# A change to a kernel

A Trainium2 kernel in raw Bass. Each change is traced through the code before it is run; then its result is given, and at the end why.

## The inputs

From the reference program:

~~~python
D_MODEL = 2048
BATCH = 1
SEQ = 256
DEPTH = 2
N_EVEN = (DEPTH + 1) // 2
N_ODD = DEPTH // 2
A_HEAD_DIM = 64
A_HEADS = D_MODEL // 128
A_KV_HEADS = A_HEADS // 8
A_WIDTH = A_HEADS * A_HEAD_DIM
A_KV_WIDTH = A_KV_HEADS * A_HEAD_DIM
WINDOW = 128
A_BLOCK = 128
ROPE_THETA = 10000.0
B_HEAD_DIM = 128
B_HEADS = (D_MODEL // 2) // B_HEAD_DIM
B_WIDTH = B_HEADS * B_HEAD_DIM
B_CHUNK = 16
LB_FLOOR = 1e-30
C_HEAD_DIM = 128
C_HEADS = D_MODEL // C_HEAD_DIM
C_WIDTH = C_HEADS * C_HEAD_DIM
C_BLOCK = 128
EVEN_SPLITS = [A_WIDTH, A_KV_WIDTH, A_KV_WIDTH, A_WIDTH, B_WIDTH, B_WIDTH, B_WIDTH, B_WIDTH]
EVEN_IN = sum(EVEN_SPLITS)
EVEN_MIX = A_WIDTH + B_WIDTH
ODD_IN = 4 * C_WIDTH
EPS = 1e-6
DEPTH_2 = 1
CHUNK = 64
MIX_WIDTH = D_MODEL
SSD_HEAD_DIM = 64
SSD_INNER = MIX_WIDTH // 2
SSD_HEADS = SSD_INNER // SSD_HEAD_DIM
SSD_GROUPS = 2
SSD_STATE = 128
SSD_CONV = 4
SSD_CONV_DIM = SSD_INNER + 2 * SSD_GROUPS * SSD_STATE
FOX_HEAD_DIM = 64
Q_BLOCK = 128
PEER_HEADS = 8
def setup_inputs(seed=0):
    out = dict(first_inputs(seed))
    for name, value in second_inputs(seed + 1).items():
        if name != "x":
            out[name + "_2"] = value
    return out
def setup_inputs(seed=0):
    import zlib
    import numpy as np
    out = dict(_drawn_inputs(seed))
    spreads = {}
    factors = {'q_norm_a': 8.0,
     'k_norm_a': 8.0,
     'sinks_a': 27.459,
     'g_norm_b': 3.469,
     'ln_odd': 2.881,
     'conv_b_2': 2.722,
     'ssd_norm_w_2': 18.788,
     'ln2_w_2': 16.911,
     'lnf_w_2': 7.884,
     'ln1_w_2': 4.268}
    for name, (base, spread) in spreads.items():
        noise = np.random.default_rng([zlib.crc32(name.encode()), seed]).standard_normal(out[name].shape)
        drawn = base * np.exp(spread * noise) if base else spread * noise
        out[name] = __import__('jax').numpy.asarray(drawn.astype(out[name].dtype))
    for name, factor in factors.items():
        out[name] = (out[name] * factor).astype(out[name].dtype)
    return out
~~~

## The kernel

This version passes the check below. Parts that the changes do not touch are left out, as marked.

~~~python
from contextlib import ExitStack
import numpy as np
import concourse.bass as bass
from concourse import mybir
F32 = mybir.dt.float32
F32R = mybir.dt.float32r
U32 = mybir.dt.uint32
BF16 = mybir.dt.bfloat16
ALU = mybir.AluOpType
ACT = mybir.ActivationFunctionType
AX = mybir.AxisListType
P = 128
T = 256
MT = T // P
D = 2048
KT = D // P
NW = 512
# ... lines 18 to 20 left out
A_HEADS, A_KV, A_HD = 16, 2, 64
B_HEADS, B_HD = 8, 128
C_HEADS, C_HD = 16, 128
S_HEADS, S_HD, S_STATE = 16, 64, 128
F_HEADS, F_HD = 16, 64
LEVELS = 7
PE_HEADS, PE_KEYS, PE_TOP = 8, 128, 16
PICKS = PE_HEADS * PE_TOP
# ... lines 29 to 36 left out
V_LN = 0
# ... lines 38 to 43 left out
V_COLS = V_CW + 48
def runs():
    out = []
    base = 0
    for phase, rs in (
# ... lines 49 to 51 left out
        ("even_out", [("w_out_even", 0, 512, 4, "res", 0)]),
        ("odd_in", [("w_in_odd", 0, 512, 4, "scaled", 0), ("w_in_odd", 2048, 512, 4, "chan", 4),
                    ("w_in_odd", 4096, 512, 4, "tok", 8), ("w_in_odd", 6144, 512, 4, "silu", 12)]),
        ("odd_out", [("w_out_odd", 0, 512, 4, "res", 0)]),
        ("two_in", [("w_in_2", 2576, 512, 2, "eighth", 5), ("w_in_2", 5648, 16, 1, "gate", 1),
                    ("w_in_2", 3600, 512, 2, "chan", 7), ("w_in_2", 4624, 512, 2, "tok", 9),
# ... lines 58 to 74 stand in the diff
TWO_TILE = last_tile("odd_out") + 1
ODD_TILE = last_tile("even_out") + 1
# ... lines 77 to 88 left out
def step_at(place, first, every, steps):
    k, r = divmod(place - first, every)
    return k if r == 0 and 0 <= k < steps else None
# ... lines 92 to 111 left out
def two_blocks(nc, a, out):
    ctx = ExitStack()
    with ctx:
        def sb(name, shape, dt=F32):
            return ctx.enter_context(nc.sbuf_tensor(name, shape, dt))
        def sem(name):
            return ctx.enter_context(nc.semaphore(name))
        with ExitStack() as layers:
            def layer_sb(name, shape, dt=F32):
                return layers.enter_context(nc.sbuf_tensor(name, shape, dt))
            HH = layer_sb("HH", [P, KT, T], F32R)
            HL = layer_sb("HL", [P, KT, T], F32R)
            WH = layer_sb("WH", [P, 8, NW], F32R)
            WL = layer_sb("WL", [P, 8, NW], F32R)
            RAW = layer_sb("RAW", [P, 4, 2048])
        UROW = sb("UROW", [P, ROWS_EACH, D])
        VROW = sb("VROW", [P, ROWS_EACH, D])
        XR = sb("XR", [P, MT, D])
        BIG = sb("BIG", [P, 16, 1024])
        WORK = sb("WORK", [P, 4096])
        YB = sb("YB", [P, 2, T])
        ID = sb("ID", [P, P])
        LE = sb("LE", [P, P])
        GT = sb("GT", [P, P])
        ONES = sb("ONES", [P, P])
        NTRI = sb("NTRI", [P, P])
        NONES = sb("NONES", [P, P])
        AMASK = sb("AMASK", [P, 384])
        FMASK = sb("FMASK", [P, 384])
        COLS = sb("COLS", [P, V_COLS])
        ROPE = sb("ROPE", [P, 2, MT, 32])
# ... lines 143 to 154 stand in the diff
            b_vec b_e b_lsg b_kin b_x b_logf b_ml b_lt b_lf b_es b_ex b_qe b_ke b_att b_am b_sum b_cross b_cx b_kx b_lev b_ov
            b_sq b_ss b_rs
            c_mask c_z c_exp c_sp c_e c_min c_w c_pv c_out
            s_dt s_e s_a s_conv s_xbc s_xt s_xd s_cb s_cbm s_ag s_seg s_ex s_l s_y s_yg s_sq s_ss s_lnrs s_rs
            k_in k_t k_c q_s q_sc tk_iota tk_idx tk_e tk_g ln_in
# ... lines 160 to 175 left out
        B_TMP = [YB[:, 0, :], YB[:, 1, :], BIG[:, 2, 256:512], BIG[:, 2, 768:1024]]
# ... lines 177 to 180 left out
        B_EX = [WORK[:, 0:1024], BIG[:, 3, :]]
        B_KE = [WORK[:, 2048:3072], BIG[:, 4, :]]
        S_SQ = [BIG[:, 7, :], BIG[:, 8, :]]
# ... lines 184 to 194 left out
        def chan(tile0, kt):
# ... lines 196 to 199 left out
        DIAG = WORK[:, 3328:3840].rearrange("p (b t) -> p b t", b=4)
        IOTA = WORK[:, 3840:3968]
        GATE = WORK[:, 1024:1280]
        TT = banks[:, 4 * 512:8 * 512]
# ... lines 204 to 209 stand in the diff
            def load_tile(r, i, parity, first):
                t = r["base"] + i
                w = a[r["w"]]
                src = w.rearrange("(k p) n -> p k n", p=P)
                for j in range(4):
                    if r["base"] > 0 or not first:
                        sp.wait_ge(s["wl_done"], 8 * (t - 1) + 2 * (j + 1))
                    dst = RAW[:, j, :].rearrange("p (k n) -> p k n", k=4)[:, :, 0:r["width"]]
                    c = bass.ds(r["c0"] + i * r["width"], r["width"])
                    sp.dma_start(dst, src[:, 4 * j:4 * j + 4, c]).then_inc(s[f"w_full{j}"], 16)
            for m in range(MT):
                sp.dma_start(XR[:, m, :], a["x"][0].rearrange("(m p) d -> p m d", p=P)[:, m, :]).then_inc(s["x_in"], 16)
            for ph in PHASES:
                over_tiles(sp, ph, load_tile)
            sp.wait_ge(s["wl_done"], 8 * N_TILES)
            keys = RAW[:, 0, :].rearrange("p (h f d) -> p h f d", h=PE_HEADS, f=2)
            for f, name in enumerate(("peer_k1_2", "peer_k2_2")):
                sp.dma_start(keys[:, :, f, :], a[name].rearrange("h n d -> n h d")).then_inc(s["k_in"], 16)
            sp.dma_start(LN2, a["ln2_w_2"].partition_broadcast(P)).then_inc(s["ln_in"], 16)
            sp.wait_ge(s["q_sc"], 8)
# ... lines 230 to 236 stand in the diff
        N_CONST = 9
        N_VEC = 12
        @block.gpsimd
        def _(pool):
# ... lines 241 to 266 left out
            pool.sem_inc(s["masks"], 1)
# ... lines 268 to 295 left out
            pool.sem_inc(s["masks"], 1)
# ... lines 297 to 351 left out
            for n in range(N_PICKS + V_LAG):
# ... lines 353 to 362 left out
                if n >= V_LAG:
# ... lines 364 to 367 left out
                    pool.indirect_dma_start(
                        VROW[:, v % ROWS_EACH, :], None, a["peer_v_2"],
                        bass.IndirectOffsetOnAxis(ap=PICK[:, m, pick:pick + 1], axis=0))\
                        .then_inc(s[f"v_row{v % ROWS_EACH}"], 16)
        @block.scalar
        def _(act):
            ch = Chain(act, s["act_chain"])
            link = ch.link
# ... lines 376 to 400 stand in the diff
                w = r["width"]
                for sub in range(8):
                    beside(8 * t + sub)
                    if sub == 4:
                        if not first:
                            leave(r, i - 1, 1 - parity, t - 1)
# ... lines 407 to 410 left out
                    if r["base"] > 0 or not first or sub >= 4:
                        act.wait_ge(s["ws_used"], 8 * t + (sub - 3))
                    raw = RAW[:, sub // 2, :].rearrange("p (k n) -> p k n", k=4)
                    k0 = 2 * (sub % 2)
                    sl = 2 * (sub % 4)
                    act.activation(WH[:, sl:sl + 2, 0:w], raw[:, k0:k0 + 2, 0:w], ACT.Copy)\
                        .then_inc(s["wh_done"], 1)
                if isinstance(i, int) and i == r["n"] - 1:
# ... lines 419 to 442 stand in the diff
                        act.activation(HH[:, kt, :], bank[4 + g % 4][:, kk * T:(kk + 1) * T], ACT.Copy,
                                       scale=COLS[:, V_LN + 16 * n + kt:V_LN + 16 * n + kt + 1])\
                            .then_inc(s["n_h"], 1)
            def y_high(c, kt=None):
                act.wait_ge(s["y_ready"], c + 1)
                act.activation(HH[:, c % 16 if kt is None else kt, :], YB[:, c % 2, :], ACT.Copy).then_inc(s["y_h"], 1)
            def y_high_eight(c, kt, tiles):
                act.wait_ge(s["y_ready"], c + 8)
                act.activation(HH[:, kt:kt + 8, :], tiles.rearrange("p a (b t) -> p (a b) t", t=T), ACT.Copy)\
                    .then_inc(s["y_h"], 8)
            big_scratch = BIG[:, 4:6, :].rearrange("p a b -> p (a b)")
            qT = WORK[:, 0:2048].rearrange("p (k t) -> p k t", k=8)
            kT = WORK[:, 2048:2560].rearrange("p (k t) -> p k t", k=2)
            def a_copy(g):
                act.wait_ge(s["qk_t"], g + 1)
                dst = qT[:, 2 * g:2 * g + 2, :] if g < 4 else kT[:, :, :]
# ... lines 459 to 510 left out
                    act.wait_ge(s["tile_free"], 8 + c)
# ... lines 512 to 527 left out
            def square_chunk(n, j):
                for m in range(MT):
                    act.activation(B_SQUARES, XR[:, m, j * NW:(j + 1) * NW], ACT.Square,
                                   accum_out=SM[:, 132 + 4 * m + j:133 + 4 * m + j]).then_inc(s["n_sq"], 1)
                    act.wait_ge(s["n_sq"], 8 * (n - 1) + 2 * j + m + 1)
# ... lines 533 to 544 left out
            def beside(place):
                if place == B_TURN + 2:
                    log_decays(0)
                i = step_at(place, B_BOUNDS + 1, 2, 2)
                if i is not None:
                    bounds_step(i)
# ... lines 551 to 564 stand in the diff
                if place == A_PREPARE + 4:
                    st = SM[:, 96:132]
                    act.wait_ge(s["aq_ready"], 1)
                    link(act.activation(st, st, ACT.Ln, bias=SM[:, 22:23], scale=1.0 / A_HD))
                    link(act.activation(st, st, ACT.Exp, scale=-0.5))
# ... lines 570 to 587 left out
                g = step_at(place, S_CONV + 5, 4, 3)
                if g is not None:
                    act.wait_ge(s["s_conv"], 4 * (g + 1))
                    act.activation(XBC[:, g * 1024:(g + 1) * 1024], XBC[:, g * 1024:(g + 1) * 1024], ACT.Silu)\
# ... lines 592 to 599 stand in the diff
            act.wait_ge(s["cols_set"], 1)
            norm_high(0)
            phase("even_in")
            def decays(u):
                act.wait_ge(s["b_es"], u + 1)
                if u == 1:
                    act.wait_ge(s["y_l"], 8)
# ... lines 607 to 610 left out
                for b in range(2):
                    ins = act.activation(B_EX[u % 2][:, 512 * b:512 * (b + 1)], bank[b][:, :], ACT.Exp)
                ins.then_inc(s["b_ex"], 1)
# ... lines 614 to 624 left out
            for i in range(2 * B_HEADS + 6):
# ... lines 626 to 631 left out
                if i >= 2 and i % 2 == 0 and i - 2 < 2 * B_HEADS:
# ... lines 633 to 636 left out
                    act.activation(CX, bank[6][:, 0:P], ACT.Copy).then_inc(s["b_cx"], 1)
                if i >= 7 and i % 2 == 1:
                    y_high(8 + (i - 7) // 2)
                if i >= 4 and i % 2 == 0 and i < 2 * B_HEADS + 4:
                    head_square((i - 4) // 2)
# ... lines 642 to 659 stand in the diff
            acol = SM[:, 64:96].rearrange("p (m h) -> p m h", m=2)
            act.wait_ge(s["masks"], 2)
            act.wait_ge(s["s_a"], 1)
            def after(h):
# ... lines 664 to 668 left out
                act.activation(g[:, 256:384], GT[:, :], ACT.Copy, scale=acol[:, 1, h:h + 1]).then_inc(s["s_ag"], 1)
# ... lines 670 to 690 left out
            for g in range(2):
                act.wait_ge(s["s_lnrs"], g + 1)
                act.activation(S_RS[g], S_RS[g], ACT.Exp, scale=-0.5).then_inc(s["s_rs"], 1)
            for g in range(2):
                act.wait_ge(s["y_ready"], 44 + 4 * g)
# ... lines 696 to 704 stand in the diff
                act.wait_ge(s["k_t"], g + 1)
                act.activation(kTp[:, g * 512:(g + 1) * 512], bank[4 + g][:, :], ACT.Copy).then_inc(s["k_c"], 1)
# ... lines 707 to 713 stand in the diff
                    .then_inc(s["tk_g"], 1)
            def square(b):
                act.activation(BIG[:, 8, 0:NW], XR[:, b // 4, (b % 4) * NW:(b % 4 + 1) * NW], ACT.Square,
                               accum_out=SM[:, 132 + b:133 + b]).then_inc(s["n_sq"], 1)
                act.wait_ge(s["n_sq"], 24 + b + 1)
# ... lines 719 to 743 left out
            rms_end(4)
        @block.vector
        def _(dve):
            ch = Chain(dve, s["dve_chain"])
# ... lines 748 to 753 stand in the diff
                for m in range(MT):
                    x = XR[:, m, bass.ds(r["c0"] + i * NW, NW)]
                    ins = dve.tensor_tensor(x, x, bank[2 * parity + m][:, :], ALU.add)
                ins.then_inc(s["tile_free"], 1)
            def split(r, i, parity, first):
                t = r["base"] + i
                w = r["width"]
                for sub in range(8):
# ... lines 762 to 769 left out
                    k0 = 2 * (sub % 2)
                    sl = 2 * (sub % 4)
                    dve.tensor_tensor(WL[:, sl:sl + 2, 0:w], raw[:, k0:k0 + 2, 0:w],
                                      WH[:, sl:sl + 2, 0:w].bitcast(F32), ALU.subtract).then_inc(s["wl_done"], 1)
                if isinstance(i, int) and i == r["n"] - 1:
# ... lines 775 to 796 stand in the diff
                        dve.scalar_tensor_tensor(
# ... lines 798 to 803 stand in the diff
            def y_low(c, kt=None):
                kt = c % 16 if kt is None else kt
                dve.wait_ge(s["y_h"], c + 1)
                dve.tensor_tensor(HL[:, kt, :], YB[:, c % 2, :], HH[:, kt, :].bitcast(F32),
                                  ALU.subtract).then_inc(s["y_l"], 1)
            def y_low_eight(c, kt, tiles):
                dve.wait_ge(s["y_h"], c + 8)
                dve.tensor_tensor(HL[:, kt:kt + 8, :], tiles.rearrange("p a (b t) -> p (a b) t", t=T),
                                  HH[:, kt:kt + 8, :].bitcast(F32), ALU.subtract).then_inc(s["y_l"], 8)
                dve.wait_ge(s["y_l"], c + 8)
# ... lines 814 to 825 left out
                    dve.wait_ge(s["tile_free"], 3)
# ... lines 827 to 977 left out
                dve.wait_ge(s["tile_free"], ODD_TILE + 13 + g)
                dve.wait_ge(s["c_out"], 4 * (g + 1))
                dve.tensor_tensor(BIG[:, g, :], BIG[:, g, :], BIG[:, 12 + g, :], ALU.mult).then_inc(s["y_ready"], 4)
# ... lines 981 to 986 left out
            def convolve(k):
# ... lines 988 to 990 left out
                link(dve.tensor_scalar(y, x, tap(3), COLS[:, V_CB + k:V_CB + k + 1], ALU.mult, ALU.add))
                for back in (1, 2, 3):
                    ins = dve.scalar_tensor_tensor(y[:, back:T], x[:, 0:T - back], tap(3 - back), y[:, back:T],
                                                   ALU.mult, ALU.add)
                    if back < 3:
                        link(ins)
# ... lines 997 to 1002 stand in the diff
                i = step_at(place, B_GATES + 2, 4, 6)
                if i is not None:
                    gates_step(i)
                i = step_at(place, C_FIRST + C_DVE_LAG, 3, C_STEPS)
                if i is not None:
# ... lines 1008 to 1021 left out
                    dve.wait_ge(s["tile_free"], TWO_TILE + 3)
# ... lines 1023 to 1029 left out
                    dve.wait_ge(s["tile_free"], TWO_TILE + 8)
# ... lines 1031 to 1040 left out
                    dve.wait_ge(s["tile_free"], TWO_TILE + 9 + k // 4)
# ... lines 1042 to 1049 left out
            for i in range(1, 2 * B_HEADS + 5):
# ... lines 1051 to 1072 left out
                if i >= 6 and i % 2 == 0:
# ... lines 1074 to 1080 left out
                    link(dve.scalar_tensor_tensor(y, bank[5 + 2 * (h % 2)][:, 0:T], COLS[:, V_GN:V_GN + 1], BRS,
                                                  ALU.mult, ALU.mult))
# ... lines 1083 to 1089 stand in the diff
                dve.wait_ge(s["y_h"], 16 + 4 * (g + 1))
                dve.tensor_tensor(HL[:, 4 * g:4 * g + 4, :], BIG[:, g, :].rearrange("p (b t) -> p b t", t=T),
                                  HH[:, 4 * g:4 * g + 4, :].bitcast(F32), ALU.subtract).then_inc(s["y_l"], 4)
# ... lines 1093 to 1099 stand in the diff
            XD = BIG[:, 14:16, :].rearrange("p a b -> p (a b)").rearrange("p (m h d) -> p m h d", m=2, h=16)
# ... lines 1101 to 1136 left out
            def ssd_low(g):
                dve.wait_ge(s["y_h"], 44 + 4 * g)
                dve.tensor_tensor(HL[:, 4 * g:4 * g + 4, :], BIG[:, g, :].rearrange("p (b t) -> p b t", t=T),
                                  HH[:, 4 * g:4 * g + 4, :].bitcast(F32), ALU.subtract).then_inc(s["y_l"], 4)
            for g in range(2):
                dve.wait_ge(s["s_rs"], g + 1)
                for j in range(4 * g, 4 * g + 4):
                    z = ZS[:, j * T:(j + 1) * T]
                    dve.scalar_tensor_tensor(z, z, COLS[:, V_SSDN + j:V_SSDN + j + 1], S_RS[g],
                                             ALU.mult, ALU.mult).then_inc(s["y_ready"], 1)
# ... lines 1147 to 1153 stand in the diff
            v16 = WORK[:, 0:256].rearrange("p (f k) -> p f k", k=16)
            v4 = WORK[:, 0:256].rearrange("p (h f k) -> p h f k", f=2, k=16)
# ... lines 1156 to 1172 left out
            def top_keys(step):
# ... lines 1174 to 1194 left out
                f, part = (r - 12) // 2, (r - 12) % 2
# ... lines 1196 to 1216 left out
            def add_outputs(m):
                dve.wait_ge(s["v_used"], PICKS * (m + 1))
                for j in range(4):
                    x = XR[:, m, j * NW:(j + 1) * NW]
                    dve.tensor_tensor(x, x, bank[j], ALU.add).then_inc(s["o_add"], 1)
            for step in range(TOP_STEPS):
                top_keys(step)
            dve.wait_ge(s["ln_in"], 16)
# ... lines 1225 to 1230 stand in the diff
                b = n % ROWS_EACH
                dve.wait_ge(s[f"u_row{b}"], 16 * (n // ROWS_EACH + 1))
                if n >= 2:
                    dve.wait_ge(s["u_dot"], n - 1)
                dve.tensor_tensor_reduce(out=JUNK[:, n % 2, :], in0=UROW[:, b, :], in1=TT, op0=ALU.mult, op1=ALU.add, scale=1.0,
# ... lines 1236 to 1252 left out
            for m in range(MT):
                for half in range(2):
                    cs = slice(half * D // 2, (half + 1) * D // 2)
# ... lines 1256 to 1258 left out
        def _(pe):
            def mm(dst, lhsT, rhs, start, stop):
                return pe.matmul(dst, lhsT, rhs, start=start, stop=stop, skip_group_check=True)
            inputs = {"even_in": ("n_l", 0), "even_out": ("y_l", 0), "odd_in": ("n_l", 16), "odd_out": ("y_l", 16),
                      "two_in": ("n_l", 32), "two_out": ("y_l", 40), "peer_q": ("n_l", 48)}
            def tile(r, i, parity, first):
# ... lines 1265 to 1267 left out
                for sub in range(8):
                    beside(8 * t + sub)
                    if sub == 0 and (r["base"] >= 2 or i >= 2):
                        pe.wait_ge(s["tile_free"], t - 1)
# ... lines 1272 to 1275 left out
                    for kk in range(2):
                        kt = 2 * sub + kk
                        sl = 2 * (sub % 4) + kk
                        last = kt == KT - 1
                        if toks:
                            for m in range(MT):
                                ms = slice(m * P, (m + 1) * P)
                                dst = bank[2 * parity + m][:, 0:w]
                                mm(dst, HH[:, kt, ms], WH[:, sl, 0:w], kt == 0, False)
                                mm(dst, HL[:, kt, ms], WH[:, sl, 0:w], False, False)
                                ins = mm(dst, HH[:, kt, ms], WL[:, sl, 0:w], False, last)
                        else:
                            for c in range(4):
                                cs = slice(c * P, (c + 1) * P)
                                dst = bank[2 * parity + c // 2][:, (c % 2) * T:(c % 2 + 1) * T]
                                mm(dst, WH[:, sl, cs], HH[:, kt, :], kt == 0 and c % 2 == 0, False)
# ... lines 1292 to 1313 stand in the diff
            kT = WORK[:, 2048:2560].rearrange("p (k t) -> p k t", k=2)
            lg = WORK[:, 0:768].rearrange("p (b c) -> p b c", b=2)
            def a_turn(g):
                if g == 4:
                    pe.wait_ge(s["qk_c"], 1)
                for kk in range(2):
                    for m in range(MT):
                        if g < 4:
                            pair = 2 * g + kk
                            o = (pair // 4) * 1024 + m * 512 + (pair % 4) * P
                            src = q_t[:, o:o + P]
                        else:
                            src = kd[:, m, kk, :]
                        ins = pe.transpose(bank[4 + g % 4][:, kk * T + m * P:kk * T + (m + 1) * P], src, ID[:, :])
                ins.then_inc(s["qk_t"], 1)
            def attend_step(p, i, score, probs, pt, value, c0):
# ... lines 1330 to 1334 left out
                if 2 <= i <= 17:
# ... lines 1336 to 1339 left out
                    for b in range(3):
                        ins = pe.transpose(bank[6][:, b * P:(b + 1) * P], probs[:, h % 2, b * P:(b + 1) * P],
# ... lines 1342 to 1367 left out
                    pe.wait_ge(s["tile_free"], TWO_TILE + 5)
# ... lines 1369 to 1376 left out
                    pe.wait_ge(s["tile_free"], TWO_TILE + 6 + h // 8)
# ... lines 1378 to 1381 left out
            def stick_step(i):
# ... lines 1383 to 1387 left out
                        pe.wait_ge(s["tile_free"], ODD_TILE + 8)
# ... lines 1389 to 1392 left out
                if 1 <= i <= C_HEADS:
                    h = i - 1
                    ps = bank[4 + h % 2]
# ... lines 1396 to 1398 left out
                    mm(ps[:, P:T], NONES[:, :], sp_[:, T:384], False, True).then_inc(s["c_e"], 1)
                if i >= 3:
                    h = i - 3
                    pe.wait_ge(s["c_w"], h + 1)
                    if h % 4 == 0:
                        pe.wait_ge(s["tile_free"], ODD_TILE + 9 + h // 4)
# ... lines 1405 to 1410 left out
            def log_decays(u):
                h, m = u // 2, u % 2
                if u >= 1:
                    pe.wait_ge(s["b_lf"], u)
# ... lines 1415 to 1420 stand in the diff
                    log_decays(0)
                i = step_at(place, C_FIRST, 3, C_STEPS)
                if i is not None:
                    stick_step(i)
                if place == A_TURN:
                    pe.wait_ge(s["masks"], 2)
# ... lines 1427 to 1434 left out
                i = step_at(place, F_FIRST, 2, ATTEND_STEPS)
                if i is not None:
                    attend_step("f_", i, f_score, F_PROBS, F_PT, f_value, 32)
            pe.wait_ge(s["masks"], 1)
            pe.wait_ge(s["vec_in"], 16 * N_VEC)
# ... lines 1440 to 1446 stand in the diff
            def level_sums(u):
                m = u % 2
# ... lines 1449 to 1455 left out
            def values(u):
                h, m = u // 2, u % 2
                ts = slice(m * P, (m + 1) * P)
                o = bank[5 + 2 * (h % 2)]
                pe.wait_ge(s["b_sum"], u + 1)
                if m == 0 and h >= 2:
                    pe.wait_ge(s["y_ready"], 8 + h - 1)
                v = BIG[:, 9 + h // 4, m * 512 + (h % 4) * P:m * 512 + (h % 4 + 1) * P]
                mm(o[:, ts], v, B_SUM[:, m, :], True, m == 0).then_inc(s["b_lev"], 1)
                if m == 1:
                    pe.wait_ge(s["b_cx"], h + 1)
                    v0 = BIG[:, 9 + h // 4, (h % 4) * P:(h % 4 + 1) * P]
                    mm(o[:, ts], v0, CX, False, True).then_inc(s["b_ov"], 1)
            def products(u):
# ... lines 1470 to 1475 left out
                for l in range(8):
                    dst = bank[2 + l // 4][:, (l % 4) * P:(l % 4 + 1) * P]
                    if l < LEVELS:
                        ins = mm(dst, B_KE[m][:, l * P:(l + 1) * P], qe[:, l, :], True, True)
                    else:
                        ins = mm(dst, chan(7, h)[:, ts], chan(5, h)[:, ts], True, True)
# ... lines 1482 to 1487 left out
            def square_sums(h):
# ... lines 1489 to 1491 left out
                mm(bank[5 + 2 * (h % 2)][:, T:2 * T], ONES[:, :], BSQ, True, True).then_inc(s["b_ss"], 1)
            for i in range(2 * B_HEADS + 4):
# ... lines 1494 to 1499 left out
                if 0 <= i - 2 < 2 * B_HEADS:
                    values(i - 2)
# ... lines 1502 to 1511 stand in the diff
            for g in range(4):
# ... lines 1513 to 1515 left out
                for j in range(4):
                    k = 4 * hh + j
                    ins = pe.transpose(bank[g % 2][:, j * P:(j + 1) * P],
                                       XBC[:, k * T + m * P:k * T + (m + 1) * P], ID[:, :])
                ins.then_inc(s["s_xt"], 1)
# ... lines 1521 to 1528 left out
            def group_sums(g):
                pe.wait_ge(s["s_sq"], g + 1)
                for j in range(4):
                    ins = mm(bank[6 + g][:, 0:T], ONES[:, :], S_SQ[g][:, j * T:(j + 1) * T], j == 0, j == 3)
                ins.then_inc(s["s_ss"], 1)
            for i in range(S_HEADS + 1):
                if i == 14:
                    group_sums(0)
                if i < S_HEADS:
                    h = i
                    g = ag[:, h % 2, :]
                    ps = bank[4 + h % 2]
# ... lines 1541 to 1546 left out
                    mm(ps[:, T:384], g[:, T:384], LE[:, :], False, True).then_inc(s["s_seg"], 1)
                if i >= 1:
# ... lines 1549 to 1553 left out
                    o = bank[j % 2][64 * (h % 2):64 * (h % 2) + 64, :]
                    mm(o[:, 0:T], XD[:, 0, h, :], sL[:, h % 2, 0:T], True, False)
# ... lines 1556 to 1562 stand in the diff
            pe.wait_ge(s["k_in"], 32)
            for g in range(4):
                for j in range(4):
                    ins = pe.transpose(bank[4 + g][:, j * P:(j + 1) * P], keys[:, 4 * g + j, :], ID[:, :])
                ins.then_inc(s["k_t"], 1)
            pe.wait_ge(s["k_c"], 4)
            for g in range(8):
                m = g // 4
                if g >= 4:
                    pe.wait_ge(s["q_sc"], g - 3)
                for j in range(4):
                    f = 4 * (g % 4) + j
                    ins = mm(bank[g % 4][:, j * P:(j + 1) * P], chan(0, f)[:, m * P:(m + 1) * P], kTp[:, f, :],
                             True, True)
                ins.then_inc(s["q_s"], 1)
            for n in range(N_PICKS):
# ... lines 1579 to 1584 left out
                for j in range(4):
                    ins = mm(bank[j], DIAG[:, n % 4, :], VROW[:, b, j * NW:(j + 1) * NW], pick == 0, pick == PICKS - 1)
# ... lines 1587 to 1593 left out
    half = A_HD // 2
# ... lines 1595 to 1612 left out
~~~

## The check

Each version is built for the chip and then run in the instruction-level simulator with its race detector on. The run must end, and the outputs must be finite and agree with the reference within bounds. A version can fail by a data race, a semaphore race, a deadlock, NaN or inf, wrong values, a read of memory that it has not written, or a refusal by the build. The simulator fills memory that was never written with NaN and refuses most reads of bytes that still belong to an earlier tile.

## Change 1, to the kernel above

~~~diff
--- before.py
+++ after.py
@@ -58,17 +58,27 @@
                     ("w_in_2", 2560, 16, 1, "gate", 0), ("w_in_2", 1024, 512, 3, "chan", 2),
                     ("w_in_2", 0, 512, 2, "silu", 0)]),
         ("two_out", [("w_out_2", 0, 512, 4, "res", 0)]),
-        ("peer_q", [("peer_wq_2", 0, 512, 4, "chan", 0)]),
+        ("peer_q", [("peer_wq_2", 0, 512, 4, "plain", 0)]),
     ):
         for w, c0, width, n, kind, dest in rs:
             out.append(dict(phase=phase, w=w, c0=c0, width=width, n=n, kind=kind, dest=dest, base=base))
             base += n
     return out
 RUNS = runs()
+SILU_TILES = {}
+for _r in RUNS:
+    if _r["kind"] == "silu":
+        _r["silu"] = sum(SILU_TILES.values())
+        SILU_TILES[_r["base"]] = _r["n"]
+NORMED = ("even_in", "odd_in", "two_in", "peer_q")
 PHASES = ["even_in", "even_out", "odd_in", "odd_out", "two_in", "two_out", "peer_q"]
 def last_tile(phase):
     return max(r["base"] + r["n"] for r in RUNS if r["phase"] == phase) - 1
+def first_tile(phase):
+    return min(r["base"] for r in RUNS if r["phase"] == phase)
 N_TILES = last_tile("peer_q") + 1
+NORM_AT = [8 * first_tile(phase) for phase in NORMED]
+XT_PARTS = ((0, 2), (2, 4), (4, 8), (8, 12))
 A_PREPARE, A_PREPARE_STEPS = 29, 15
 A_TURN = A_PREPARE + 2 * A_PREPARE_STEPS - 2
 A_FIRST = A_TURN + 3
@@ -143,12 +153,14 @@
         BC = sb("BC", [P, 208])
         SM = sb("SM", [P, 160])
         DTF = sb("DTF", [P, 2, MT, 16])
+        RS = sb("RS", [P, T])
+        RDIAG = sb("RDIAG", [P, MT, P])
         banks = ctx.enter_context(nc.psum_tensor("bank", [P, 8 * 512], F32))
         bank = [banks[:, 512 * i:512 * (i + 1)] for i in range(8)]
         names = """
             const_in vec_in masks vec_t cols_set x_in lnf_in out_done eps_set act_chain dve_chain pool_chain
             w_full0 w_full1 w_full2 w_full3 wh_done wl_done ws_used tile_free
-            n_rstd n_sq n_sum n_x n_t n_h n_l y_ready y_h y_l
+            n_rstd n_sq n_sum n_x n_t n_xt n_h n_l r_diag r_row r_set t_scaled y_ready y_h y_l
             aq_ready qk_t qk_c
             a_score a_soft a_exp a_rcp a_pn a_pt a_ptc a_pv
             f_score f_soft f_exp f_rcp f_pn f_pt f_ptc f_pv f_lg f_lf f_v f_e
@@ -204,6 +216,7 @@
         JUNK = BIG[:, 0:4, :].rearrange("p (m a) b -> p m (a b)", m=2)
         LNF = BIG[:, 4:6, :].rearrange("p a b -> p (a b)")
         LN2 = BIG[:, 6:8, :].rearrange("p a b -> p (a b)")
+        XT = BIG[:, 12:15, :].rearrange("p a (b t) -> p (a b) t", t=T)
         block = ctx.enter_context(nc.Block())
         @block.sync
         def _(sp):
@@ -230,7 +243,7 @@
             sp.dma_start(LNF, a["lnf_w_2"].partition_broadcast(P)).then_inc(s["lnf_in"], 16)
             for part in range(2 * MT):
                 m, half = part // 2, part % 2
-                sp.wait_ge(s["n_x"], 17 + part)
+                sp.wait_ge(s["n_x"], 1 + part)
                 sp.dma_start(out[0].rearrange("(m p) d -> p m d", p=P)[:, m, half * D // 2:(half + 1) * D // 2],
                              BIG[:, part, :]).then_inc(s["out_done"], 16)
             sp.wait_ge(s["out_done"], 16 * 2 * MT)
@@ -376,25 +389,25 @@
             pending = []
             def leave(r, i, parity, t):
                 kind = r["kind"]
+                if kind in ("res", "chan", "scaled", "eighth"):
+                    return
+                if kind == "silu":
+                    act.wait_ge(s["t_scaled"], r["silu"] + i + 1)
+                    x = BIG[:, r["dest"] + i, :]
+                    act.activation(x, x, ACT.Silu).then_inc(s["tile_free"], 1)
+                    return
                 act.wait_ge(s["ws_used"], 8 * (t + 1))
-                if kind == "res":
-                    return
+                if kind != "plain":
+                    act.wait_ge(s["n_rstd"], NORMED.index(r["phase"]) + 1)
                 for b in range(2):
                     ps = bank[2 * parity + b]
+                    rstd = SM[:, 20 + b:21 + b]
                     if kind == "gate":
-                        dst, src = DTF[:, r["dest"], b, :], ps[:, 0:16]
-                    elif kind == "tok" or kind in ("chan", "silu", "scaled", "eighth"):
+                        ins = act.activation(DTF[:, r["dest"], b, :], ps[:, 0:16], ACT.Copy, scale=rstd)
+                    else:
                         w = r["width"]
-                        dst = BIG[:, bass.ds(r["dest"] + i, 1), b * 512:b * 512 + w].rearrange("p o n -> p (o n)")
-                        src = ps[:, 0:w]
-                    if kind == "silu":
-                        ins = act.activation(dst, src, ACT.Silu)
-                    elif kind == "scaled":
-                        ins = act.activation(dst, src, ACT.Copy, scale=float(C_HD) ** -0.5)
-                    elif kind == "eighth":
-                        ins = act.activation(dst, src, ACT.Copy, scale=float(F_HD) ** -0.5)
-                    else:
-                        ins = act.activation(dst, src, ACT.Copy)
+                        ins = act.activation(BIG[:, r["dest"] + i, b * 512:b * 512 + w], ps[:, 0:w], ACT.Copy,
+                                             scale=rstd if kind == "tok" else 1.0)
                 ins.then_inc(s["tile_free"], 1)
             def split(r, i, parity, first):
                 t = r["base"] + i
@@ -419,24 +432,41 @@
                     pending.append((r, i, parity, t))
             def phase(name):
                 over_tiles(act, name, split)
-                leave(*pending.pop())
+                if name.endswith("out"):
+                    pending.pop()
+                else:
+                    leave(*pending.pop())
             def fetch_ln():
                 link(act.activation(SM[:, 144:145], SM[:, 23:24], ACT.Ln))
             def rms(n, scratch):
+                act.wait_ge(s["x_in"], 32)
                 ss = SM[:, 16:18]
                 for m in range(MT):
                     link(act.activation(scratch, XR[:, m, :], ACT.Square, accum_out=ss[:, m:m + 1]))
                 link(act.activation(SM[:, 18:20], ss, ACT.Ln, bias=SM[:, 22:23], scale=1.0 / D))
                 act.activation(SM[:, 20:22], SM[:, 18:20], ACT.Exp, scale=-0.5).then_inc(s["n_rstd"], 1)
-            def rms_rest(n):
-                square_chunk(n, 3)
-                rms_end(n)
             def rms_end(n):
                 act.wait_ge(s["n_sum"], n)
                 link(act.activation(SM[:, 18:20], SM[:, 16:18], ACT.Ln, bias=SM[:, 22:23], scale=1.0 / D))
                 act.activation(SM[:, 20:22], SM[:, 18:20], ACT.Exp, scale=-0.5).then_inc(s["n_rstd"], 1)
-            def norm_high(n):
-                for g in range(8):
+            def xt_out(n, i):
+                for g in (2 * i, 2 * i + 1):
+                    act.wait_ge(s["n_t"], 8 * n + g + 1)
+                    for kk in range(2):
+                        kt = 2 * g + kk
+                        act.activation(XT[:, kt, :], bank[4 + g % 4][:, kk * T:(kk + 1) * T], ACT.Copy,
+                                       scale=COLS[:, V_LN + 16 * n + kt:V_LN + 16 * n + kt + 1])\
+                            .then_inc(s["n_xt"], 1)
+            def norm_parts(n):
+                act.wait_ge(s["ws_used"], NORM_AT[n])
+                act.wait_ge(s["n_xt"], 12 * n)
+                for k0, k1 in XT_PARTS:
+                    act.activation(HH[:, k0:k1, :], XT[:, k0:k1, :], ACT.Copy).then_inc(s["n_h"], k1 - k0)
+                norm_high(n, 6)
+                act.wait_ge(s["tile_free"], NORM_AT[n] // 8)
+                square_chunk(n, 3)
+            def norm_high(n, first=0):
+                for g in range(first, 8):
                     act.wait_ge(s["n_t"], 8 * n + g + 1)
                     for kk in range(2):
                         kt = 2 * g + kk
@@ -551,14 +581,26 @@
                 i = step_at(place, B_GATES, 4, 6)
                 if i is not None:
                     gates_step(i)
+                if place == NORM_AT[0] + 3:
+                    rms(0, big_scratch)
                 for n, phase_ in ((1, "even_out"), (2, "odd_out"), (3, "two_out")):
-                    if place == 8 * last_tile(phase_) + 7:
+                    i = step_at(place, NORM_AT[n] - 17, 8, 3)
+                    if i is not None:
+                        xt_out(n, i)
+                    if place == NORM_AT[n] + 3:
+                        norm_parts(n)
+                    if place == NORM_AT[n] + 4:
                         fetch_ln()
+                        rms_end(n)
                     t0 = last_tile(phase_) - 3
                     j = step_at(place, 8 * (t0 + 1) + 6, 8, 3)
                     if j is not None:
                         act.wait_ge(s["tile_free"], t0 + j + 1)
                         square_chunk(n, j)
+                for n in range(3):
+                    if place == NORM_AT[n] + 10:
+                        act.wait_ge(s["r_row"], n + 1)
+                        act.activation(RS[:, :], bank[4][:, 0:T], ACT.Copy).then_inc(s["r_set"], 1)
                 i = step_at(place, C_FIRST + C_ACT_LAG, 3, C_STEPS)
                 if i is not None:
                     stick_step(i)
@@ -592,8 +634,6 @@
                         .then_inc(s["s_xbc"], 1)
             act.wait_ge(s["eps_set"], 1)
             fetch_ln()
-            act.wait_ge(s["x_in"], 32)
-            rms(0, big_scratch)
             act.wait_ge(s["vec_t"], 1)
             act.activation(COLS[:, 0:V_ROWS], bank[0][:, 0:V_ROWS], ACT.Copy)
             act.activation(COLS[:, V_CW:V_COLS], bank[0][:, V_ROWS:V_ROWS + 48], ACT.Copy).then_inc(s["cols_set"], 1)
@@ -642,18 +682,12 @@
                 if i >= 5 and i % 2 == 1 and i < 2 * B_HEADS + 5:
                     head_rms((i - 5) // 2)
             phase("even_out")
-            act.wait_ge(s["tile_free"], last_tile("even_out") + 1)
-            rms_rest(1)
-            norm_high(1)
             phase("odd_in")
             for g in range(4):
                 act.wait_ge(s["y_ready"], 16 + 4 * (g + 1))
                 act.activation(HH[:, 4 * g:4 * g + 4, :], BIG[:, g, :].rearrange("p (b t) -> p b t", t=T), ACT.Copy)\
                     .then_inc(s["y_h"], 4)
             phase("odd_out")
-            act.wait_ge(s["tile_free"], last_tile("odd_out") + 1)
-            rms_rest(2)
-            norm_high(2)
             phase("two_in")
             sE = WORK[:, 768:1536].rearrange("p (b c) -> p b c", b=2)
             ag = WORK[:, 0:768].rearrange("p (b c) -> p b c", b=2)
@@ -696,9 +730,6 @@
                 act.activation(HH[:, 4 * g:4 * g + 4, :], BIG[:, g, :].rearrange("p (b t) -> p b t", t=T), ACT.Copy)\
                     .then_inc(s["y_h"], 4)
             phase("two_out")
-            act.wait_ge(s["tile_free"], last_tile("two_out") + 1)
-            rms_rest(3)
-            norm_high(3)
             phase("peer_q")
             kTp = BIG[:, 4:6, :].rearrange("p a b -> p (a b)")
             for g in range(4):
@@ -707,7 +738,8 @@
             SC = BIG[:, 8:12, :].rearrange("p a b -> p (a b)")
             for g in range(8):
                 act.wait_ge(s["q_s"], g + 1)
-                act.activation(SC[:, g * 512:(g + 1) * 512], bank[g % 4][:, :], ACT.Copy).then_inc(s["q_sc"], 1)
+                act.activation(SC[:, g * 512:(g + 1) * 512], bank[g % 4][:, :], ACT.Copy,
+                               scale=SM[:, 20 + g // 4:21 + g // 4]).then_inc(s["q_sc"], 1)
             def gate_exp(m):
                 act.wait_ge(s["tk_e"], m + 1)
                 act.activation(GATE[:, m * PICKS:(m + 1) * PICKS], GATE[:, m * PICKS:(m + 1) * PICKS], ACT.Exp)\
@@ -748,6 +780,20 @@
             link = ch.link
             pending = []
             def leave(r, i, parity, t):
+                if r["kind"] in ("chan", "silu", "scaled", "eighth"):
+                    dve.wait_ge(s["r_set"], NORMED.index(r["phase"]) + 1)
+                    dve.wait_ge(s["ws_used"], 8 * (t + 1))
+                    rs = RS[:, :].unsqueeze(1).broadcast_to([P, 2, T])
+                    for b in range(2):
+                        dst = BIG[:, r["dest"] + i, b * 512:(b + 1) * 512].rearrange("p (c t) -> p c t", c=2)
+                        ps = bank[2 * parity + b].rearrange("p (c t) -> p c t", c=2)
+                        if r["kind"] in ("chan", "silu"):
+                            ins = dve.tensor_tensor(dst, ps, rs, ALU.mult)
+                        else:
+                            by = float(C_HD if r["kind"] == "scaled" else F_HD) ** -0.5
+                            ins = dve.scalar_tensor_tensor(dst, ps, by, rs, ALU.mult, ALU.mult)
+                    ins.then_inc(s["t_scaled" if r["kind"] == "silu" else "tile_free"], 1)
+                    return
                 if r["kind"] != "res":
                     return
                 dve.wait_ge(s["ws_used"], 8 * (t + 1))
@@ -775,22 +821,15 @@
                     pending.append((r, i, parity, t))
             def phase(name):
                 over_tiles(dve, name, split)
-                leave(*pending.pop())
+                if not name.endswith("out"):
+                    leave(*pending.pop())
             xn = BIG[:, 0:4, :].rearrange("p (m a) b -> p m (a b)", m=2)
             def sum_squares(n):
                 dve.wait_ge(s["n_sq"], 8 * n)
                 dve.tensor_reduce(SM[:, 16:18], SM[:, 132:140].rearrange("p (m j) -> p m j", m=2), AX.X, ALU.add)\
                     .then_inc(s["n_sum"], 1)
-            def norm_low(n):
-                if n >= 1:
-                    sum_squares(n)
-                dve.wait_ge(s["n_rstd"], n + 1)
-                for half in range(2):
-                    cs = slice(half * D // 2, (half + 1) * D // 2)
-                    for m in range(MT):
-                        dve.tensor_scalar(xn[:, m, cs], XR[:, m, cs], SM[:, 20 + m:21 + m], None, ALU.mult)\
-                            .then_inc(s["n_x"], 1)
-                for g in range(8):
+            def norm_low(n, first=0):
+                for g in range(first, 8):
                     dve.wait_ge(s["n_h"], 16 * n + 2 * g + 2)
                     for kk in range(2):
                         kt = 2 * g + kk
@@ -798,6 +837,20 @@
                             HL[:, kt, :], bank[4 + g % 4][:, kk * T:(kk + 1) * T],
                             COLS[:, V_LN + 16 * n + kt:V_LN + 16 * n + kt + 1],
                             HH[:, kt, :].bitcast(F32), ALU.mult, ALU.subtract).then_inc(s["n_l"], 1)
+            def norm_parts(n):
+                for k0, k1 in XT_PARTS:
+                    dve.wait_ge(s["n_h"], 16 * n + k1)
+                    dve.tensor_tensor(HL[:, k0:k1, :], XT[:, k0:k1, :], HH[:, k0:k1, :].bitcast(F32), ALU.subtract)\
+                        .then_inc(s["n_l"], k1 - k0)
+                    if k0 == 0:
+                        leave(*pending.pop())
+                norm_low(n, 6)
+                sum_squares(n)
+            def diagonal(n):
+                dve.wait_ge(s["n_rstd"], n + 1)
+                for m in range(MT):
+                    ins = dve.tensor_scalar(RDIAG[:, m, :], ID[:, :], SM[:, 20 + m:21 + m], None, ALU.mult)
+                ins.then_inc(s["r_diag"], 1)
             def y_wait(c):
                 if c >= 2:
                     dve.wait_ge(s["y_l"], c - 1)
@@ -997,6 +1050,12 @@
                     else:
                         ins.then_inc(s["s_conv"], 1)
             def beside(place):
+                for n in range(1, 4):
+                    if place == NORM_AT[n] + 3:
+                        norm_parts(n)
+                for n in range(3):
+                    if place == NORM_AT[n] + 6:
+                        diagonal(n)
                 i = step_at(place, B_BOUNDS, 2, 3)
                 if i is not None:
                     bounds_step(i)
@@ -1083,7 +1142,6 @@
                     dve.tensor_tensor(y, y, chan(11, h), ALU.mult).then_inc(s["y_ready"], 1)
             y_low(15)
             phase("even_out")
-            norm_low(1)
             phase("odd_in")
             c_gate(3)
             def c_low(g):
@@ -1093,7 +1151,6 @@
             for g in range(4):
                 c_low(g)
             phase("odd_out")
-            norm_low(2)
             phase("two_in")
             dve.wait_ge(s["tile_free"], last_tile("two_in") + 1)
             DT = S_DT
@@ -1147,7 +1204,6 @@
             for g in range(2):
                 ssd_low(g)
             phase("two_out")
-            norm_low(3)
             phase("peer_q")
             dve.wait_ge(s["q_sc"], 8)
             SC = BIG[:, 8:12, :].rearrange("p (m a) b -> p m (a b)", m=2)
@@ -1225,6 +1281,7 @@
             for n in range(N_PICKS):
                 m, pick = n // PICKS, n % PICKS
                 if pick == 0:
+                    dve.wait_ge(s["n_rstd"], 4)
                     if m == 1:
                         dve.wait_ge(s["u_dot"], n)
                     link(dve.scalar_tensor_tensor(TT, XR[:, m, :], SM[:, 20 + m:21 + m], LN2, ALU.mult, ALU.mult))
@@ -1292,22 +1349,22 @@
                                 mm(dst, WH[:, sl, cs], HL[:, kt, :], False, False)
                                 ins = mm(dst, WL[:, sl, cs], HH[:, kt, :], False, last)
                     ins.then_inc(s["ws_used"], 1)
-            xn = BIG[:, 0:4, :].rearrange("p (m a) b -> p m (a b)", m=2)
-            def norm_t(n):
-                for g in range(8):
-                    if g % 4 == 0:
-                        pe.wait_ge(s["n_x"], 4 * n + 2 + g // 2)
-                    if g >= 4:
-                        pe.wait_ge(s["n_l"], 16 * n + 2 * (g - 3))
+            def norm_t(n, groups):
+                for g in groups:
+                    if g >= 4 and n == 0:
+                        pe.wait_ge(s["n_l"], 2 * (g - 3))
+                    elif g >= 4:
+                        pe.wait_ge(s["n_xt"], 12 * (n - 1) + 2 * (g - 3))
                     for kk in range(2):
                         for m in range(MT):
                             c0 = (2 * g + kk) * P
                             ins = pe.transpose(bank[4 + g % 4][:, kk * T + m * P:kk * T + (m + 1) * P],
-                                               xn[:, m, c0:c0 + P], ID[:, :])
+                                               XR[:, m, c0:c0 + P], ID[:, :])
                     ins.then_inc(s["n_t"], 1)
             def phase(name):
                 over_tiles(pe, name, tile)
-                pe.wait_ge(s["tile_free"], last_tile(name) + 1)
+                if not name.endswith("out"):
+                    pe.wait_ge(s["tile_free"], last_tile(name) + 1)
             q_t = BIG[:, 0:2, :].rearrange("p a b -> p (a b)")
             kd = WORK[:, 3584:4096].rearrange("p (m g c) -> p m g c", m=2, g=2)
             qT = WORK[:, 0:2048].rearrange("p (k t) -> p k t", k=8)
@@ -1415,6 +1472,20 @@
                 pe.transpose(bank[4][:, m * P:(m + 1) * P], B_LOGF[:, h * T + m * P:h * T + (m + 1) * P], ID[:, :])\
                     .then_inc(s["b_lt"], 1)
             def beside(place):
+                for n in range(1, 4):
+                    i = step_at(place, NORM_AT[n] - 21, 8, 3)
+                    if i is not None:
+                        pe.wait_ge(s["tile_free"], NORM_AT[n] // 8 - 3 + i)
+                        norm_t(n, (2 * i, 2 * i + 1))
+                    if place == NORM_AT[n] + 1:
+                        pe.wait_ge(s["tile_free"], NORM_AT[n] // 8)
+                        norm_t(n, (6, 7))
+                for n in range(3):
+                    if place == NORM_AT[n] + 8:
+                        pe.wait_ge(s["r_diag"], n + 1)
+                        for m in range(MT):
+                            ins = mm(bank[4][:, m * P:(m + 1) * P], ONES[:, :], RDIAG[:, m, :], True, True)
+                        ins.then_inc(s["r_row"], 1)
                 if place == B_TURN:
                     pe.wait_ge(s["a_soft"], A_HEADS)
                     pe.wait_ge(s["b_logf"], B_HEADS)
@@ -1440,7 +1511,8 @@
             pe.transpose(bank[0][:, 0:V_ROWS], WORK[0:V_ROWS, 0:P], ID[0:V_ROWS, 0:V_ROWS])
             pe.transpose(bank[0][:, V_ROWS:V_ROWS + 48], WORK[0:48, P:2 * P], ID[0:48, 0:48]).then_inc(s["vec_t"], 1)
             pe.wait_ge(s["cols_set"], 1)
-            norm_t(0)
+            pe.wait_ge(s["x_in"], 32)
+            norm_t(0, range(8))
             phase("even_in")
             msf = MS.rearrange("p l i -> p (l i)")
             qe = WORK[:, 1024:2048].rearrange("p (l i) -> p l i", l=8)
@@ -1502,10 +1574,8 @@
                 if i >= 4 and i % 2 == 0:
                     square_sums((i - 4) // 2)
             phase("even_out")
-            norm_t(1)
             phase("odd_in")
             phase("odd_out")
-            norm_t(2)
             phase("two_in")
             XBC = BIG[:, 11:14, :].rearrange("p a b -> p (a b)")
             pe.wait_ge(s["s_xbc"], 3)
@@ -1556,7 +1626,6 @@
                     mm(o[:, P:T], XD[:, 1, h, :], sL[:, h % 2, T:384], False, True).then_inc(s["s_y"], 1)
             group_sums(1)
             phase("two_out")
-            norm_t(3)
             phase("peer_q")
             keys = RAW[:, 0, :].rearrange("p (f d) -> p f d", f=16)
             kTp = BIG[:, 4:6, :].rearrange("p a b -> p (a b)").rearrange("p (f d) -> p f d", f=16)
~~~

### Trace

1. Hunks in order.
- Runs: peer_q becomes "plain"; adds silu counts, `NORM_AT`, `XT_PARTS`.
- Buffers: `RS`, `RDIAG`, semaphores `n_xt r_diag r_row r_set t_scaled`, and `XT` over BIG slots 12 to 14.
- SP: output waits `n_x` at 1+part.
- ACT: `leave` handles tok, gate, plain and the silu pass; adds `xt_out`, `norm_parts`, a bank 4 to `RS` copy, moved `rms(0)`, scaled `q_sc`.
- DVE: `leave` multiplies by `RS`; adds `norm_parts`, `diagonal`, an `n_rstd` wait before TT; drops the `xn` writes of `norm_low`.
- PE: transposes XR inside the out phases, adds the ONES by `RDIAG` product in bank 4, drops the end-of-out `tile_free` wait.

2. Space. The first extent is 98304 B of layers. XR, BIG, WORK and YB add 100352, the six square masks 3072, AMASK and FMASK 3072, and ROPE, BC, SM, DTF 2240. COLS has `V_ROWS`+48 columns, at most 704 B if `V_ROWS` fits 128 partitions. That is 207744, and with 2048 new 209792, below about 208 KiB (the Trainium skill's SBUF page). `ROWS_EACH` is unseen; six rows each equal the layer extent.

3. Algebra. PE forms sum over k of ONES[k,p] times diag(rstd)[k,t], so `RS[p,t]` is rstd of token t. Channel tiles hold tokens in the free dimension and take `RS`; tok and gate tiles hold tokens on partitions and take `SM[:, 20+b]`. Silu is scaled first, then activated. For peer keys, `g // 4` is m, matching the scale column. Each DVE op has one PSUM input and an SBUF `rs` broadcast, and writes SBUF. Legal. The `toks` line is left out, so the layout of "plain" cannot be confirmed there.

4. Transposes in an out phase; let N = NORM_AT/8. PE runs i=0 at 8(N-3)+3 and waits `tile_free` N-3: tiles through N-4 are added, so columns 0..511 are final. Does that wait deadlock? DVE's shown subs 0..3 need no later PE work, and a `leave` at sub 4 (as printed for ACT; DVE's line is left out) supplies the count. i=2 at 8N-5 waits N-1. Its g=4 reuses bank 4 after `n_xt` reaches 12(n-1)+2, which `xt_out(n,0)` reached at 8N-17. g=5 needs +4, also reached. Groups 6 and 7 need +6 and +8, from i=1. No bank is overwritten early.

5. Phase boundary, n=1. ACT at 8N+3 waits `ws_used` 8N, so PE is done with HH, then raises `n_h` by 2,2,4,4 to 28. DVE's first part waits 18, raises `n_l` to 18, then pops the last res `leave`, which gives `tile_free` N. PE at sub 0 needs only the first K pair; at 8N+1 it waits `tile_free` N, then transposes kt 12..15. ACT `norm_high(n,6)` waits `n_t` 15 and 16. Is there a cycle? WH and WL subs 0..2 were made before 8N+3, so PE reaches 8N+1 with its operands present. ACT then squares chunk 3, reaching `n_sq` 8; DVE sums, `n_sum` 1; ACT at 8N+4 ends the rms. The chain finishes, and the same counts hold for n=3 (`n_h` 50 at first, `n_sum` 3).

6. Row of rstd. ACT 8N+4 gives `n_rstd`, DVE 8N+6 `r_diag`, PE 8N+8 `r_row`, ACT 8N+10 `r_set`. The first leave is at 8N+12. All run forward in place. For n=0, `rms(0)` sits at place 3 and waits `x_in`; its BIG 4..5 scratch precedes every BIG store behind `r_set` or on ACT. Bank 4 reuse later: tile base+2 waits for the first freed tile, which follows the `RS` read. Attention turns start at 57.

7. `tile_free` now has increments from both ACT and DVE. Could ACT free tile t before DVE frees t-1? ACT waits `ws_used` 8(t+1), which requires WL sub 7 of tile t, behind DVE's leave of t-1 on its strict FIFO queue (the Trainium skill's TensorE page). In the other direction, WH sub 4 of tile t follows ACT's leave of t-1, and DVE's leave of t needs PE results that used it. Each count is met in tile order. Silu: `t_scaled` counts silu tiles in execution order, and DVE reaches it without any later WH. No race follows.

8. XT contents. ACT writes slots 12..14 in even_out after `y_high(15)`, so the reads of `chan(11,h)` have finished. In odd_out the gates at 12+g were multiplied before `y_ready` 32, which ACT awaited. In two_out PE's reads of XD precede its `n_t`. XT is last read in `norm_parts`, before DVE stores new slots. `B_SQUARES` is used by ACT between `xt_out` calls, and its address is left out; nothing printed puts it in XT.

9. Overwrites. RDIAG is rewritten after DVE has waited the previous `r_set`. `RS` is rewritten after `r_diag` follows all earlier DVE leaves. SM 16..17: `sum_squares(2)` follows `diagonal(1)`'s `n_rstd` wait, and the final sum follows the added `n_rstd` 4. SM 20..21: for n = 1 to 3 ACT has passed `r_row`, so DVE's read in `diagonal` finished. SM 132..139 is refilled after `n_sum`.

10. Same-engine reads. ACT's `q_sc` scale reads SM 20 without an `n_rstd` wait. PE's `q_s` follows its end-of-phase wait on ACT's last `tile_free`, later than the Exp on that FIFO, so the `q_s` wait closes it. ID in `diagonal(0)` is covered through PE's masks wait, `n_t` and `n_h`.

11. Removed waits. `n_x` formerly counted 16 norm increments; only the final four remain, matching 1+part. PE's dropped end wait is replaced by the wait at 8N+1 and by tile t+1's wait. HH and HL are protected by `ws_used` 8N.

12. Weighing. No printed line yields a certain fault. The riskiest new access is the shared `tile_free` count guarding the parity banks, closed by DVE's wait `dve.wait_ge(s["ws_used"], 8 * (t + 1))` and its ACT twin. Residual doubt lies in unseen `toks`, `B_SQUARES` and the fox schedule. The forecast is a pass.

Verdict before the run: it passes the check (chance of passing: 77 in 100).

### Result

The version failed with a data race.

~~~text
RaceCondition: Single-core race (core 0)
READ(ONES) without proper synchronization with prior op WRITE(ONES) which is Pool instruction #29, but this READ is only synchronized with Pool instructions through #28.
Prior Instruction I-557 :  PL Memset out=[dt.float32@ONES_set:[[128, 128], [1, 128]]] mode=Const constant=1065353216  update:S[pool_chain]++1
Current Instruction I-10080 :  PE Matmult wait:S[r_diag]>=1 out=[dt.float32@bank_set+2048:[[4096, 128], [1, 128]]] in=[dt.float32@RDIAG_set:[[256, 128], [1, 128]], dt.float32@ONES_set:[[128, 128], [1, 128]]] start_tensor_calc=True stop_tensor_calc=True tile_size=(128, 128) tile_position=(0, 0) 
~~~

## Trying a fix

The message says that PE's product of `ONES` and `RDIAG` (I-10080), which waits `r_diag` 1, read `ONES` ordered only after Pool instructions through #28, while the memset of `ONES` (I-557) is #29. Change 1 put this product at place `NORM_AT[0] + 8`, which is 8. Before it PE has waited only `masks` 1. The Pool code is partly left out, but #29 likely lies between the two `pool.sem_inc(s["masks"], 1)` lines, so `masks` 2 covers it. PE takes that wait only at `A_TURN`, 29 + 30 - 2 = 57. The `r_diag` wait orders DVE's `RDIAG`, which reads `ID`, and says nothing of `ONES`. A repair can supply PE's wait for `masks` 2 before the first product. At the product it leaves the start-up transposes free. The other printed reads of `ONES` come after place 57.

~~~diff
--- before.py
+++ after.py
@@ -1483,4 +1483,5 @@
                 for n in range(3):
                     if place == NORM_AT[n] + 8:
+                        pe.wait_ge(s["masks"], 2)
                         pe.wait_ge(s["r_diag"], n + 1)
                         for m in range(MT):
~~~

With `masks` at 2, PE is ordered after the Pool's second group of constants, likely including memset #29, before it reads `ONES`. The count is never reset in printed code, so the same wait holds at the two later products. The new risk is a deadlock if the left-out Pool lines before the second increment need later PE work, which is unlikely for constants. A second fault past this early place, hidden so far, weighs more. Chance of passing: 72 in 100.

The patched version passed the check.

The run confirms that `masks` 2 orders the `ONES` write before the product, which the try had only called likely, as those Pool lines are left out; it was not run on a chip. The patch cures the fault. PE now waits for Pool's second group at place 8, not 57. At n = 1 and 2 the wait is already met. It might also stand before `norm_t(0, range(8))`, if the left-out Pool lines need no later PE work; that was not run.

## Why change 1 failed

Before the change, PE's printed reads of ONES all came after its `masks` 2 wait at `A_TURN`, so that wait protected them without being written beside them. The new product moved the first read ahead of it.

Rule: a read of what another engine wrote needs a semaphore path from that write, for each operand. The Trainium skill's overview page says that engines run in parallel and synchronize only through semaphores. A chip has the same hazard: a late memset gives a wrong rstd row. That timing is not run.

The trace in hindsight. Step 6 fell short at "The first leave is at 8N+12. All run forward in place." The places are right, but it followed `r_diag`, `r_row` and `r_set` and did not ask who writes ONES, the product's other operand. Step 10 asked that of ID, "covered through PE's masks wait", without saying that this wait is for 1. The left-out Pool lines hide which increment follows the memset, but nothing printed closed the question, and the patched version's pass with the wait for 2 settles it. Step 12 was wrong to forecast a pass and to call the shared `tile_free` count the riskiest new access: the fault was the product's early read of ONES, which its list of doubts leaves out.

Step 7 rests the `tile_free` order on DVE's in-order queue, from its leave of tile t-1 to the later `wl_done`; that is an order of increments, and neither run contradicts it. The Trainium skill's VectorE page warns that queue order alone does not make a same-engine read-after-write safe, and step 10 leans partly on such order ("later than the Exp on that FIFO"); neither run names a fault at either place.

To carry over. When a change adds an early read of a constant another engine fills, match the reader's earlier wait value to the increment that follows that constant's write, for every operand and at the first loop trip.
